# A change to a kernel

A Trainium2 kernel in raw Bass. Each change is traced through the code before it is run; then its result is given, and at the end why.

## The inputs

From the reference program:

~~~python
D_MODEL = 2048
BATCH = 1
SEQ = 256
DEPTH = 2
CHUNK = 64
D_MIX = D_MODEL
N_MIXERS = 4
GROUP_W = D_MIX // N_MIXERS
LRU_HEADS = 4
LRU_BLOCK = GROUP_W // LRU_HEADS
LRU_CONV = 4
LRU_C = 8.0
SCONV_W = 3
GLA_HEADS = 4
GLA_DK = GROUP_W // (2 * GLA_HEADS)
GLA_DV = GROUP_W // GLA_HEADS
GLA_RANK = 16
GLA_TAU = 16.0
ATT_HEADS = 4
ATT_HD = GROUP_W // ATT_HEADS
ATT_PREV_CHUNKS = 8
ATT_BAND = ATT_PREV_CHUNKS + 1
REL_CLIP = 256
N_GROUPS = 4
EXPERTS_PER_GROUP = 4
N_EXPERTS = N_GROUPS * EXPERTS_PER_GROUP
TOP_K = 2
D_EXPERT = D_MODEL // 4
LN_EPS = 1e-5
RMS_EPS = 1e-6
DN_ALPHA = (2 * DEPTH) ** 0.25
DN_BETA = (8 * DEPTH) ** -0.25
IN_SPLITS = (GROUP_W, GROUP_W,
             GROUP_W, GROUP_W, GROUP_W,
             GLA_HEADS * GLA_DK, GLA_HEADS * GLA_DK, GROUP_W, GROUP_W, GLA_RANK,
             GROUP_W, GROUP_W, GROUP_W)
D_IN = sum(IN_SPLITS)
SPLIT_POINTS = tuple(int(p) for p in np.cumsum(IN_SPLITS)[:-1])
~~~

The reference program's inputs, by name, type and shape:

~~~text
x: float32 [1, 256, 2048]
ln0_g: float32 [2048]
ln0_b: float32 [2048]
w_in: float32 [2, 2048, 5648]
conv_a_w: float32 [2, 4, 512]
conv_a_b: float32 [2, 512]
lru_wa: float32 [2, 4, 128, 128]
lru_ba: float32 [2, 512]
lru_wx: float32 [2, 4, 128, 128]
lru_bx: float32 [2, 512]
lru_lam: float32 [2, 512]
conv_b_w: float32 [2, 3, 512]
gla_wa2: float32 [2, 16, 256]
gla_ba2: float32 [2, 256]
gla_norm_w: float32 [2, 512]
att_rel_bias: float32 [2, 4, 513]
w_out: float32 [2, 2048, 2048]
ln1_g: float32 [2, 2048]
ln1_b: float32 [2, 2048]
w_rg: float32 [2, 2048, 4]
b_rg: float32 [2, 4]
w_re: float32 [2, 2048, 16]
b_re: float32 [2, 16]
w_gate: float32 [2, 16, 2048, 512]
w_up: float32 [2, 16, 2048, 512]
w_down: float32 [2, 16, 512, 2048]
ln2_g: float32 [2, 2048]
ln2_b: float32 [2, 2048]
~~~

## The kernel

This version passes the check below. Parts that the changes do not touch are left out, as marked.

~~~python
from contextlib import ExitStack
import itertools
import numpy as np
import concourse.bass as bass
from concourse import mybir
F32 = mybir.dt.float32
F32R = mybir.dt.float32r
I32 = mybir.dt.int32
U32 = mybir.dt.uint32
ALU = mybir.AluOpType
ACT = mybir.ActivationFunctionType
AX = mybir.AxisListType
P = 128
BLK = 32
KB = 256
BIG = 3.0e38
NEG = -1.0e30
W_IN = [("cqk", 2560), ("ax", 0), ("cv", 3072), ("dq", 4112), ("dk", 4624), ("cg", 3584), ("dv", 5136),
        ("ag", 512), ("bc", 1536), ("bh", 2048), ("bb", 1024)]
TOKEN_MAJOR = ("cv", "dv")
C_A = 4096
RANK = 16
MIX_K = (8, 0, 12, 4)
ROWS = {"conv_a_w": (0, 16), "conv_a_b": (16, 4), "lru_ba": (20, 4), "lru_bx": (24, 4), "lru_lam": (28, 4),
        "conv_b_w": (32, 12), "gla_ba2": (44, 2), "gla_norm_w": (46, 4)}
NROWS = 50
class Signal:
    def __init__(self, sem, per_layer):
        self.sem, self.per_layer = sem, per_layer
    def at(self, layer, k):
        return layer * self.per_layer + k
def trunk(nc, x, ln0_g, ln0_b, w_in, conv_a_w, conv_a_b, lru_wa, lru_ba, lru_wx, lru_bx, lru_lam, conv_b_w,
          gla_wa2, gla_ba2, gla_norm_w, att_rel_bias, w_out, ln1_g, ln1_b, w_rg, b_rg, w_re, b_re,
          w_gate, w_up, w_down, ln2_g, ln2_b, out):
    _, T, D = x.shape
    L, E = w_gate.shape[0], w_gate.shape[1]
    F = w_gate.shape[3]
    KD = D // P
    KF = F // P
    NT = T // P
    CH = 64
    HEADS = 4
    G = w_rg.shape[2]
    NR = G + E
    NB_MAX = 2 * T // BLK + E
    N_IN = len(W_IN)
    N_OUT = D // 512
    NQ = 4 * (N_IN + N_OUT)
    UNITS = 6
    AHEAD = 3
    SLOTS = 9
    PER_E = 6
    FIXED = 2
    assert NQ % UNITS == 0 and T == 256 and D == 2048 and F == 512
    ALPHA = float((2 * L) ** 0.25)
    LN_EPS, RMS_EPS = 1e-5, 1e-6
    LRU_C, TAU = 8.0, 16.0
    ctx = ExitStack()
    with ctx:
        def sb(name, shape, dt=F32):
            return ctx.enter_context(nc.sbuf_tensor(name, shape, dt))
        def semaphore(name):
            return ctx.enter_context(nc.semaphore(name))
        def signal(name, per_layer):
            return Signal(semaphore(name), per_layer)
        h = sb("h", [P, NT, D])
        room_at = (nc.sbuf_base + 31) // 32 * 32
        room = sb("room", [P, 184 * KB])
        ring_at, arena_at = room_at, room_at + 96 * 1024
        SLOT_KIB = (64, 80, 112, 0, 16, 128, 32, 48, 96)
        def part(name, shape, at):
            return nc.alloc_sbuf_tensor_at(name, shape, F32R, offset=at)
        def area(kib, words):
            return room[:, (96 + kib) * KB:(96 + kib) * KB + words]
        def unit(kib):
            return area(kib, 1024)
        def late(kib, words):
            return room[:, (64 + kib) * KB:(64 + kib) * KB + words]
        def blocks(ap, n):
            return ap.rearrange("p (b t) -> p b t", b=n)
# ... lines 81 to 110 left out
        gain_1 = area(56, D)
# ... lines 112 to 119 left out
        shift_rows = area(54, 512)
# ... lines 121 to 130 left out
        ident, ones, before, anti = sb("ident", [P, P]), sb("ones", [P, P]), sb("before", [P, P]), sb("anti", [P, P])
# ... lines 132 to 148 left out
        def small(at, shape):
            n = int(np.prod(shape))
            ap = area(83, 512)[:, at:at + n]
            if len(shape) == 2:
                return ap.rearrange("p (a b) -> p a b", b=shape[1])
            return ap.rearrange("p (a b c) -> p a b c", b=shape[1], c=shape[2])
        def early(at, shape):
            ap = xe[:, at:at + int(np.prod(shape))]
            if len(shape) == 3:
                return ap.rearrange("p (a b c) -> p a b c", b=shape[1], c=shape[2])
            return ap.rearrange("p (a b c d) -> p a b c d", b=shape[1], c=shape[2], d=shape[3])
# ... lines 160 to 164 left out
        M = small(294, (3, NT, 16))
# ... lines 166 to 173 left out
        over = sb("over", [P, 16, T // BLK - 1])
        carry = sb("carry", [P, 1])
        tabi = sb("tabi", [P, 6, 16], I32)
        first_key = sb("first_key", [P, 16])
        ps = ctx.enter_context(nc.psum_tensor("ps", [P, 8, 512], F32))
        def banks(b, n):
            return ps[:, b:b + n, :].rearrange("p b n -> p (b n)")
        def w_raw(i):
            return room[:, i * 2048:i * 2048 + 2048].rearrange("p (k n) -> p k n", k=4)
        def slot_words(u):
            at = SLOT_KIB[u % SLOTS] * KB
            return room[:, at:at + 4096]
        def unit_gu(u):
            return slot_words(u).rearrange("p (m k n) -> p m k n", m=2, k=4)
        def unit_down(u):
            return slot_words(u).rearrange("p (f n) -> p f n", f=2)
        w_loaded = [semaphore(f"w_loaded_{i}") for i in range(UNITS)]
        w_rounded, w_split, w_used = (signal(n, NQ) for n in ("w_rounded", "w_split", "w_used"))
        unit_loaded = [semaphore(f"unit_loaded_{s}") for s in range(SLOTS)]
        x_loaded = [[semaphore(f"x_loaded_{t}{i}") for i in range(2)] for t in range(NT)]
        par_loaded, lnc_loaded, lnc0_loaded = semaphore("par_loaded"), semaphore("lnc_loaded"), semaphore("lnc0_loaded")
        mask_ready = signal("mask_ready", 1)
        small_loaded, bias_loaded = signal("small_loaded", 16 * 5), signal("bias_loaded", 16)
        pads_ready = semaphore("pads_ready")
        router_loaded = signal("router_loaded", 16 * 4)
        lru_loaded = signal("lru_loaded", 16 * 2)
        gb_in_loaded = semaphore("gb_in_loaded")
        gb1_loaded = signal("gb1_loaded", 32)
        stored = semaphore("stored")
        consts = semaphore("consts")
        par_T, par_ready = semaphore("par_T"), semaphore("par_ready")
        sp_in, sp_exp, cs_ready = semaphore("sp_in"), semaphore("sp_exp"), semaphore("cs_ready")
        eps_ready = semaphore("eps_ready")
        sc_last, last_added, std_last = (
            signal("sc_last", 4 * NT), signal("last_added", 4 * NT), signal("std_last", NT))
        var_ready, std_ready = semaphore("var_ready"), semaphore("std_ready")
        xn_ready = [semaphore(f"xn_ready_{t}") for t in range(NT)]
        xnT_done, hT_act, hT_dve = (semaphore(n) for n in ("xnT_done", "hT_act", "hT_dve"))
        h_ready = semaphore("h_ready")
# ... lines 213 to 224 left out
        u_ready, gates_done, gates_free, at_ready, om_ready, mult_ready, lru_done = (
            signal(n, 1) for n in ("u_ready", "gates_done", "gates_free", "at_ready", "om_ready", "mult_ready",
                                   "lru_done"))
        mixb_ready = signal("mixb_ready", 2)
        mix_rounded, mix_split = signal("mix_rounded", 4), signal("mix_split", 4)
# ... lines 230 to 232 left out
        fold_ready = semaphore("fold_ready")
        logits_done, ex_in, ex_ready, m_ready, ranks_done, tab_ready = (
            signal(n, 1) for n in ("logits_done", "ex_in", "ex_ready", "m_ready", "ranks_done", "tab_ready"))
        rows_zero, hk_ready = signal("rows_zero", 1), signal("hk_ready", NT)
        weighed_ready, place_done, y_rest = semaphore("weighed_ready"), semaphore("place_done"), semaphore("y_rest")
        tab_first = signal("tab_first", 1)
        first_hot, first_gathered, first_rows, first_turned = (
            signal(n, 1) for n in ("first_hot", "first_gathered", "first_rows", "first_turned"))
        hot_ready, xrow_done, xrow_ready, xT_done, xe_ready, gu_done, sg_ready, hm_ready, hmT_done, hmT_ready = (
            semaphore(n) for n in ("hot_ready", "xrow_done", "xrow_ready", "xT_done", "xe_ready", "gu_done",
                                   "sg_ready", "hm_ready", "hmT_done", "hmT_ready"))
        y_done, y_ready, place_ready, sc_done, added = (
            semaphore(n) for n in ("y_done", "y_ready", "place_ready", "sc_done", "added"))
        gu_quarter, y_half = [semaphore(f"gu_quarter_{i}") for i in range(3)], semaphore("y_half")
        block = ctx.enter_context(nc.Block())
        def expert_row(eng, row, e):
            lo, hi = {0: (1, T // BLK), 1: (0, 4096), 2: (0, E - 1), 3: (1, 4096), 4: (E, NB_MAX), 5: (E - 1, 4096)}[row]
            return eng.value_load(tabi[0:1, row, bass.ds(e, 1)], min_val=lo, max_val=hi)
        def bank_order(head):
            return (head % 2) * 2 + head // 2
        def load_parameters(eng, l):
            for name, ap in (("conv_a_w", conv_a_w), ("conv_b_w", conv_b_w)):
                r0, n = ROWS[name]
                eng.dma_start(par_rows[l * NROWS + r0:l * NROWS + r0 + n, :],
                              ap[l].rearrange("k (b c) -> (k b) c", c=P)).then_inc(par_loaded, 16)
            for name, ap in (("conv_a_b", conv_a_b), ("lru_ba", lru_ba), ("lru_bx", lru_bx), ("lru_lam", lru_lam),
                             ("gla_ba2", gla_ba2), ("gla_norm_w", gla_norm_w)):
                r0, n = ROWS[name]
                eng.dma_start(par_rows[l * NROWS + r0:l * NROWS + r0 + n, :],
                              ap[l].rearrange("(b c) -> b c", c=P)).then_inc(par_loaded, 16)
        @block.sync
        def _(eng):
            def load_quarter(l, n):
                s, q = n // 4, n % 4
                if s < N_IN:
                    c0 = W_IN[s][1]
                    src = w_in[l, :, c0:c0 + 512].rearrange("(p k) n -> p k n", k=KD)[:, 4 * q:4 * q + 4, :]
                else:
                    c0, k0 = (s - N_IN) * 512, MIX_K[q]
                    src = w_out[l, :, c0:c0 + 512].rearrange("(k p) n -> p k n", p=P)[:, k0:k0 + 4, :]
                if n >= UNITS:
                    eng.wait_ge(w_used.sem, w_used.at(l, n - UNITS + 1))
                eng.dma_start(w_raw(n % UNITS), src).then_inc(w_loaded[n % UNITS], 16)
            def load_entry(l):
                if l:
                    last_block = expert_row(eng, 3, E - 1)
                    eng.wait_ge(gu_done, last_block)
                for n in range(2):
                    load_quarter(l, n)
                if l:
                    eng.wait_ge(y_done, last_block)
                for n in range(2, UNITS):
                    load_quarter(l, n)
                if l == 0:
                    for v in range(2 * L):
                        for m in range(2):
                            src = ((ln1_g, ln1_b), (ln2_g, ln2_b))[v % 2][m][v // 2]
                            eng.dma_start(lnc[:, v + 1, m, :], src.rearrange("(p k) -> p k", k=KD)).then_inc(lnc_loaded, 16)
                    for m in range(1, L):
                        load_parameters(eng, m)
                eng.wait_ge(pads_ready, l + 1)
                for c in range(4):
                    eng.dma_start(c_wa2[32 * c:32 * c + RANK, :], gla_wa2[l]).then_inc(small_loaded.sem, 16)
                eng.dma_start(c_wca[:, :, 0:RANK], w_in[l, :, C_A:C_A + RANK].rearrange("(p k) n -> p k n", k=KD)
                              ).then_inc(small_loaded.sem, 16)
                load_vectors(*((ln0_g, ln0_b) if l == 0 else (ln2_g[l - 1], ln2_b[l - 1])))
            def load_vectors(g, b):
                for m, v in enumerate((g, b)):
                    eng.dma_start(gb_in[:, m, :], v.rearrange("(o n) -> o n", o=1).to_broadcast([P, D])
                                  ).then_inc(gb_in_loaded, 16)
            for t in range(NT):
                for i in range(2):
                    eng.dma_start(h[:, t, 1024 * i:1024 * i + 1024], x[0, t * P:t * P + P, 1024 * i:1024 * i + 1024]
                                  ).then_inc(x_loaded[t][i], 16)
            load_entry(0)
            for l in range(L):
                for m, w in enumerate((lru_wa, lru_wx)):
                    eng.dma_start(r_w[:, m, :, :], w[l].rearrange("h i j -> i h j")).then_inc(lru_loaded.sem, 16)
                for n in range(UNITS, 18):
                    load_quarter(l, n)
                eng.wait_ge(gsc_done.sem, gsc_done.at(l, 1))
                rb = att_rel_bias[l]
                src = bass.AP(tensor=rb.tensor, offset=rb.offset + P + 1,
                              ap=[[1, P], [att_rel_bias.shape[2], HEADS], [1, T]])
                eng.dma_start(blocks(a_H, HEADS), src).then_inc(bias_loaded.sem, 16)
                for n in range(18, 40):
                    load_quarter(l, n)
                eng.wait_ge(att_pT.sem, att_pT.at(l, 1))
                eng.dma_start(wr[:, :, 0:G], w_rg[l].rearrange("(p k) g -> p k g", k=KD)).then_inc(router_loaded.sem, 16)
                eng.dma_start(wr[:, :, G:NR], w_re[l].rearrange("(p k) g -> p k g", k=KD)).then_inc(router_loaded.sem, 16)
                eng.dma_start(br[:, 0:G], b_rg[l:l + 1].to_broadcast([P, G])).then_inc(router_loaded.sem, 16)
                eng.dma_start(br[:, G:NR], b_re[l:l + 1].to_broadcast([P, E])).then_inc(router_loaded.sem, 16)
                for n in range(40, NQ):
                    load_quarter(l, n)
                eng.wait_ge(mix_split.sem, mix_split.at(l, 4))
                def weights(w, e):
                    if e < FIXED:
                        return w[l, e]
                    return w.rearrange("l e a b -> (l e) a b")[bass.ds(l * E + number, 1)].rearrange("o a b -> (o a) b")
                for u in range(PER_E * E):
                    e, i = u // PER_E, u % PER_E
                    if u == SLOTS:
                        eng.wait_ge(rows_zero.sem, rows_zero.at(l, 1))
                        eng.dma_start(gain_1, ln1_g[l:l + 1].to_broadcast([P, D])).then_inc(gb1_loaded.sem, 16)
                        eng.dma_start(shift_rows[0:P:BLK, :], ln1_b[l].rearrange("(c n) -> c n", c=4)).then_inc(gb1_loaded.sem, 16)
                    if e == FIXED and i == 0:
                        eng.wait_ge(tab_ready.sem, tab_ready.at(l, 1))
                    if e >= FIXED and i == 0:
                        number = expert_row(eng, 2, e)
                    if u >= SLOTS:
                        if u == SLOTS:
                            eng.wait_ge(tab_first.sem, tab_first.at(l, 1))
                        if u == SLOTS or (u - SLOTS) % PER_E == 0:
                            last_block = expert_row(eng, 3, (u - SLOTS) // PER_E)
                        eng.wait_ge((*gu_quarter, gu_done, y_half, y_done)[(u - SLOTS) % PER_E], last_block)
                    elif u == 2:
                        eng.wait_ge(w_used.sem, w_used.at(l, 4 * N_IN))
                    elif u == 3:
                        eng.wait_ge(w_used.sem, w_used.at(l, NQ - 4))
                    elif u == 4:
                        eng.wait_ge(w_used.sem, w_used.at(l, NQ - 2))
                    elif u == 6:
                        eng.wait_ge(w_used.sem, w_used.at(l, NQ))
                    if i < 4:
                        for m, w in enumerate((w_gate, w_up)):
                            src = weights(w, e).rearrange("(p k) n -> p k n", k=KD)
                            eng.dma_start(unit_gu(u)[:, m], src[:, 4 * i:4 * i + 4, :]).then_inc(unit_loaded[u % SLOTS], 16)
                    else:
                        src = weights(w_down, e).rearrange("(k p) n -> p k n", p=P)
                        for f in range(2):
                            eng.dma_start(unit_down(u)[:, f, :], src[:, 2 * (i - 4) + f, :]
                                          ).then_inc(unit_loaded[u % SLOTS], 16)
                if l + 1 < L:
                    load_entry(l + 1)
                else:
                    eng.wait_ge(y_done, expert_row(eng, 3, E - 1))
                    load_vectors(ln2_g[l], ln2_b[l])
            eng.wait_ge(h_ready, NT * L + 1)
            eng.dma_start(out[0, 0:P, :], h[:, 0, :]).then_inc(stored, 16)
            for i in range(2):
                sl = slice(i * D // 2, (i + 1) * D // 2)
# ... lines 374 to 376 left out
        def var_count(n, t):
            return NT * ((n + 1) // 2) + t + 1
        @block.gpsimd
        def _(eng):
# ... lines 381 to 408 left out
            def affine(vectors):
                for t in range(NT):
                    eng.tensor_tensor(h[:, t, :], h[:, t, :], vectors[:, 0, :], ALU.mult)
                eng.drain()
                for t in range(NT):
                    eng.tensor_tensor(h[:, t, :], h[:, t, :], vectors[:, 1, :], ALU.add).then_inc(h_ready, 1)
            for l in range(L):
# ... lines 416 to 419 left out
                eng.wait_ge(gb_in_loaded, 32 * (l + 1))
                eng.wait_ge(w_used.sem, w_used.at(l, 21))
                affine(gb_in)
                if l + 1 < L:
# ... lines 424 to 427 left out
        def _(eng):
            def round_w(l, n):
                if n >= 4:
                    eng.wait_ge(w_used.sem, w_used.at(l, n - 3))
                eng.wait_ge(w_loaded[n % UNITS], 16 * (l * (NQ // UNITS) + n // UNITS + 1))
                eng.activation(w_hi[n % 4][:], w_raw(n % UNITS), ACT.Copy).then_inc(w_rounded.sem, 1)
            def root(n, t):
                eng.wait_ge(var_ready, var_count(n, t))
                eng.activation(rstd[:, t, 0:1], rstd[:, t, 1:2], ACT.Sqrt).then_inc(std_ready, 1)
            def transposed(n, c, dst):
                eng.wait_ge(xnT_done, n // 2 * 8 + c + 1)
                for k in (2 * c, 2 * c + 1):
                    last = eng.activation(dst[:, k, :], ps[:, c, (k % 2) * T:(k % 2) * T + T], ACT.Identity,
                                          bias=lnc[:, n, 1, k:k + 1], scale=lnc[:, n, 0, k:k + 1])
                last.then_inc(hT_act, 1)
            def entry(l):
                def rounded(q, k0=0):
                    if k0 != 0 or q > 0:
                        eng.wait_ge(hT_dve, 4 * l + q + 1)
                    k = slice(4 * q + k0, 4 * q + (4 if q else k0 + 2))
                    eng.activation(hT_hi[:, k, :], hT[:, k, :], ACT.Copy).then_inc(hT_rounded.sem, 1)
# ... lines 449 to 466 left out
            for m, v in enumerate((ln0_g, ln0_b)):
                eng.dma_start(lnc[:, 0, m, :], v.rearrange("(p k) -> p k", k=KD)).then_inc(lnc0_loaded, 16)
            load_parameters(eng, 0)
            eng.drain().then_inc(added, 16)
# ... lines 471 to 475 left out
            for l in range(L):
                def rounds(first, end):
                    for n in range(first, end):
                        round_w(l, n)
                def evacuate(s, dst, func=ACT.Copy, scale=1.0):
                    b = 2 * (s % 2)
                    eng.wait_ge(w_used.sem, w_used.at(l, 4 * s + 4))
                    for i in range(2):
                        eng.activation(dst[:, i * 512:i * 512 + 512], ps[:, b + i, :], func, scale=scale
                                       ).then_inc(z_evac.sem, 1)
# ... lines 486 to 569 left out
                def round_mix(k):
                    eng.activation(mix_hi[k][:], mixT[:, k:k + 4, :], ACT.Copy).then_inc(mix_rounded.sem, 1)
                round_mix(8)
                evacuate(8, b_c)
                rounds(39, 41)
                eng.wait_ge(lru_done.sem, lru_done.at(l, 1))
                round_mix(0)
                rounds(41, 43)
                evacuate(9, b_h)
                rounds(43, 47)
                eng.wait_ge(w_used.sem, w_used.at(l, 4 * N_IN))
                round_mix(12)
                eng.wait_ge(mixb_ready.sem, mixb_ready.at(l, 2))
                round_mix(4)
                rounds(47, NQ)
                def half_evac(t, b):
                    eng.wait_ge(half_turned.sem, half_turned.at(l, 4 * t + b + 1))
                    eng.activation(hT_r[:, 4 * b:4 * b + 4, t * P:t * P + P], ps[:, 4 - 4 * t + b, :], ACT.Copy
                                   ).then_inc(hr_act.sem, 1)
                def logits_evac(t):
                    eng.wait_ge(lgp_done.sem, lgp_done.at(l, t + 1))
                    eng.activation(lgp[:, t * P:t * P + P], ps[:, 4, t * P:t * P + P], ACT.Copy).then_inc(lgp_ready.sem, 1)
                def by_features(t):
                    eng.activation(h_k[:, t], h[:, t, :].rearrange("a (p k) -> a k p", k=KD), ACT.Copy
                                   ).then_inc(hk_ready.sem, 1)
# ... lines 595 to 606 left out
                def copy_of(done, count, dst, b, ready):
                    eng.wait_ge(done, count)
                    eng.activation(dst, ps[:, b, 0:dst.shape[1]], ACT.Copy).then_inc(ready, 1)
# ... lines 610 to 640 left out
        def _(eng):
            def turn(n, early):
                def part(c, t):
                    for k in (2 * c, 2 * c + 1):
                        o = (k % 2) * T + t * P
                        last = eng.transpose(ps[:, c, o:o + P], h[:, t, k:D:KD], ident[:])
                    return last
# ... lines 648 to 655 left out
            def keep_busy(n, bank):
                for _ in range(n):
                    eng.matmul(ps[:, bank, 0:P], ones[:], ident[:], start=True, stop=True)
            def after_turn(n):
                eng.wait_ge(hT_act, 2 * n + 1)
                keep_busy(6, 0)
# ... lines 662 to 665 left out
            for l in range(L):
                def project(s, first, end):
# ... lines 668 to 670 left out
                    for q in range(first, end):
# ... lines 672 to 674 left out
                        for ks, o in itertools.product(parts, range(2 if name in TOKEN_MAJOR else 4)):
                            if s == 0 and o == 0:
                                eng.wait_ge(hT_split.sem, hT_split.at(l, q + 2 if q else ks[0] // 2 + 1))
                            for k in ks:
                                kk = 4 * q + k
                                hi, lo = w_hi[n % 4][:, k, :], w_lo[n % UNITS][:, k, :]
                                for j, (x_, w_) in enumerate(((hT_hi, hi), (hT_hi, lo), (hT_lo, hi))):
# ... lines 682 to 685 left out
                                    else:
                                        last = eng.matmul(ps[:, b + o // 2, (o % 2) * T:(o % 2) * T + T],
                                                          w_[:, o * P:o * P + P], x_[:, kk, :],
                                                          start=opens and o % 2 == 0, stop=ends and o % 2 == 1)
                        last.then_inc(w_used.sem, 1)
                project(0, 0, 4)
                if l == 0:
# ... lines 693 to 798 left out
                def turn_half(t):
                    eng.wait_ge(xn_ready[t], 2 * l + 2)
                    for b in range(4):
                        for k in range(4):
                            last = eng.transpose(ps[:, 4 - 4 * t + b, k * P:k * P + P], h[:, t, 4 * b + k:D:KD], ident[:])
                        last.then_inc(half_turned.sem, 1)
                def router(t):
                    eng.wait_ge(hr_act.sem, hr_act.at(l, 4 + 2 * t))
                    if t:
                        eng.wait_ge(hr_dve.sem, hr_dve.at(l, 2))
                    for k in range(KD):
                        c = 32 * (k % 4)
                        last = eng.matmul(ps[c:c + 32, 4, t * P:t * P + P], wr[:, k, :], hT_r[:, k, t * P:t * P + P],
                                          start=(k < 4), stop=(k >= KD - 4), tile_position=(0, c))
                    last.then_inc(lgp_done.sem, 1)
                    eng.wait_ge(lgp_ready.sem, lgp_ready.at(l, t + 1))
                    return eng.matmul(ps[:, 5, t * NR:t * NR + NR], lgp[:, t * P:t * P + P], fold[:, 0:NR],
                                      start=True, stop=True)
                for c in range(N_OUT):
                    s = N_IN + c
                    b = 2 * (s % 2)
                    if c == 0:
                        eng.wait_ge(z_evac.sem, z_evac.at(l, 2 * (N_IN - 1)))
                    elif c >= 2:
                        eng.wait_ge(res_add.sem, res_add.at(l, 2 * (c - 2) + 2))
                    def half(q, t):
                        n, k0 = 4 * s + q, MIX_K[q]
                        if t == 0:
                            eng.wait_ge(w_split.sem, w_split.at(l, n + 1))
                        for k in range(4):
                            hi, lo = w_hi[n % 4][:, k, :], w_lo[n % UNITS][:, k, :]
                            for j, (m, w) in enumerate(((mix_hi[k0], hi), (mix_hi[k0], lo), (mix_lo[k0], hi))):
                                last = eng.matmul(ps[:, b + t, :], m[:, k, t * P:t * P + P], w,
                                                  start=(q == 0 and k == 0 and j == 0), stop=(q == 3 and k == 3 and j == 2))
                        return last
                    if c < N_OUT - 1:
                        for q in range(4):
                            if c == 0:
                                eng.wait_ge(mix_split.sem, mix_split.at(l, q + 1))
                            elif c == 1 and q == 0:
                                eng.wait_ge(mixb_ready.sem, mixb_ready.at(l, 2))
                            half(q, 0)
                            half(q, 1).then_inc(w_used.sem, 1)
                    else:
                        for q in range(4):
                            last = half(q, 0)
                        last.then_inc(out_first.sem, 1)
                        for q in range(4):
                            if q == 3:
                                turn_half(0)
                            half(q, 1).then_inc(w_used.sem, 1)
                    if c == 1:
                        eng.wait_ge(wr_ready.sem, wr_ready.at(l, 1))
# ... lines 852 to 860 left out
                eng.matmul(ps[:, 1, 32:48], ones[:], M[:, 2, 0, :], start=False, stop=False)
                eng.matmul(ps[:, 1, 32:48], ones[:], M[:, 2, 1, :], start=False, stop=True).then_inc(ranks_done.sem, 1)
                keep_busy(4, 7)
                def gather(ready, count, done):
                    eng.wait_ge(ready, count)
                    for t in range(NT):
                        for c in range(4):
                            r0 = BLK * c
                            last = eng.matmul(ps[r0:r0 + BLK, 3, :], hot[:, t, :],
                                              h_k[:, t, 4 * c:4 * c + 4, :],
                                              start=(t == 0), stop=(t == NT - 1), tile_position=(0, r0))
                    last.then_inc(done, 1)
                def turn_rows(ready, count, done):
                    eng.wait_ge(ready, count)
                    for q in range(4):
                        last = eng.transpose(ps[:, 3, q * P:q * P + P], xrow[:, q * P:q * P + P], ident[:])
                    last.then_inc(done, 1)
                def scatter_rows(bank, c, t):
                    r0 = BLK * c
                    for i, y in enumerate((y_hi, y_lo)):
                        last = eng.matmul(ps[:, bank, :], place[r0:r0 + BLK, t * P:t * P + P], y[r0:r0 + BLK, :],
                                          start=(i == 0), stop=(i == 1), tile_position=(r0, 0))
                    return last
                def scatter(g, t):
                    if t == 0:
                        eng.wait_ge(place_ready, g + l + 1)
                        eng.wait_ge(y_rest, g + 1)
                    for c in range(4):
                        r0 = BLK * c
                        eng.wait_ge(added, g * 8 + 4 * t + c + 13)
                        scatter_rows(4 + c, c, t).then_inc(sc_done, 1)
# ... lines 892 to 898 left out
                    for t in range(NT):
                        for c in range(4):
                            r0 = BLK * c
                            last = eng.matmul(ps[r0:r0 + BLK, 1, P + T:P + T + 1], weighed[:, t, :], ones[:, 0:1],
                                              start=(t == 0), stop=(t == 1), tile_position=(0, r0))
                    last.then_inc(place_done, 1)
                def expert_block(g, first_unit, period):
                    def loaded(u):
                        per_layer = len(range(u % SLOTS, PER_E * E, SLOTS))
                        eng.wait_ge(unit_loaded[u % SLOTS], period * 64 + 32 * (per_layer * l + u // SLOTS + 1))
                    eng.wait_ge(xe_ready, g + 1)
                    for i in range(4):
                        u = first_unit + i
                        loaded(u)
                        for k in range(4):
                            x0 = (4 * k + i) * BLK
                            for c in range(4):
                                r0 = BLK * c
                                last = eng.matmul(ps[r0:r0 + BLK, 0, 0:2 * P], xe[:, x0:x0 + BLK],
                                                  unit_gu(u)[:, :, k, c * P:c * P + P],
                                                  start=(i == 0 and k == 0), stop=(i == 3 and k == 3), tile_position=(0, r0))
                        if i < 3:
                            last.then_inc(gu_quarter[i], 1)
                    last.then_inc(gu_done, 1)
                    gather(hot_ready, g + 1, xrow_done)
                    scatter(g, 0)
                    eng.wait_ge(hm_ready, g + 1)
                    eng.transpose(ps[:, 1, 0:P], hmid, ident[:]).then_inc(hmT_done, 1)
                    turn_rows(xrow_ready, g + 1, xT_done)
                    eng.wait_ge(hmT_ready, g + 1)
                    for f in range(KF):
                        u = first_unit + 4 + f // 2
                        if f % 2 == 0:
                            loaded(u)
                        for c in range(4):
                            r0 = BLK * c
                            last = eng.matmul(ps[r0:r0 + BLK, 2, :], hmT[:, BLK * f:BLK * f + BLK],
                                              unit_down(u)[:, f % 2, c * 512:c * 512 + 512],
                                              start=(f == 0), stop=(f == KF - 1), tile_position=(0, r0))
                        if f == 1:
                            last.then_inc(y_half, 1)
                            scatter(g, 1)
                            place_block(g)
                    last.then_inc(y_done, 1)
                eng.wait_ge(hk_ready.sem, hk_ready.at(l, NT))
                gather(first_hot.sem, first_hot.at(l, 1), first_gathered.sem)
                eng.wait_ge(tab_first.sem, tab_first.at(l, 1))
                g0, nb = expert_row(eng, 1, 0), expert_row(eng, 4, 0)
                turn_rows(first_rows.sem, first_rows.at(l, 1), first_turned.sem)
                def expert(e, first_unit, period):
                    if first_unit == PER_E * FIXED:
                        eng.wait_ge(tab_ready.sem, tab_ready.at(l, 1))
                    n, g1 = expert_row(eng, 0, e), expert_row(eng, 1, e)
                    with eng.Fori(0, n) as j:
                        expert_block(g1 + j, first_unit, period)
                with eng.Fori(0, E // 3) as period:
                    for i in range(3):
                        expert(period * 3 + i, PER_E * i, period)
                expert(E - 1, PER_E * (E - 1), 0)
                eng.wait_ge(place_ready, g0 + nb + l + 1)
                eng.wait_ge(y_rest, g0 + nb + 1)
                for t in range(NT):
                    for c in range(4):
                        r0 = BLK * c
                        if t == 0:
                            eng.wait_ge(added, (g0 + nb) * 8 + c + 13)
                        scatter_rows(4 - 4 * t + c, c, t).then_inc(sc_last.sem, 1)
# ... lines 966 to 971 left out
        def _(eng):
            def tt(o, a, b, op):
                return eng.tensor_tensor(o, a, b, op)
            def ts(o, a, s1, s2, op0, op1=None):
                return eng.tensor_scalar(o, a, s1, s2, op0, op1) if op1 is not None else eng.tensor_scalar(o, a, s1, None, op0)
            def split_w(l, n):
                eng.wait_ge(w_rounded.sem, w_rounded.at(l, n + 1))
                tt(w_lo[n % UNITS][:], w_raw(n % UNITS), w_hi[n % 4][:].bitcast(F32), ALU.subtract
                   ).then_inc(w_split.sem, 1)
            def variance(t, eps):
                eng.drain()
                eng.bn_aggr(mv[:, t, :], stats[:, t, :, :].rearrange("p c s -> p (c s)"))
                eng.drain()
                ts(rstd[:, t, 1:2], mv[:, t, 1:2], eps, None, ALU.add).then_inc(var_ready, 1)
            def normalize(n, t):
                eng.wait_ge(std_ready, var_count(n, t))
                eng.reciprocal(rstd[:, t, 1:2], rstd[:, t, 0:1])
                eng.drain()
                ts(h[:, t, :], h[:, t, :], mv[:, t, 0:1], rstd[:, t, 1:2], ALU.subtract, ALU.mult).then_inc(xn_ready[t], 1)
            def transposed(n, c, dst):
                eng.wait_ge(xnT_done, n // 2 * 8 + c + 1)
                for k in (2 * c, 2 * c + 1):
                    last = ts(dst[:, k, :], ps[:, c, (k % 2) * T:(k % 2) * T + T], lnc[:, n, 0, k:k + 1],
                              lnc[:, n, 1, k:k + 1], ALU.mult, ALU.add)
                last.then_inc(hT_dve, 1)
            def entry(l):
                def rest(q, k0=0):
                    eng.wait_ge(hT_rounded.sem, hT_rounded.at(l, q + 2 if q else k0 // 2 + 1))
                    k = slice(4 * q + k0, 4 * q + (4 if q else k0 + 2))
                    tt(hT_lo[:, k, :], hT[:, k, :], hT_hi[:, k, :].bitcast(F32), ALU.subtract).then_inc(hT_split.sem, 1)
# ... lines 1002 to 1032 left out
            def softplus():
# ... lines 1034 to 1054 left out
                ts(cs[:], s3, LRU_C, None, ALU.mult)
                ts(csn[:], s3, -LRU_C, None, ALU.mult).then_inc(cs_ready, 1)
            eng.wait_ge(consts, 1)
            eng.tensor_reduce(fold[:], ident[:].rearrange("p (c n) -> p n c", c=4), AX.X, ALU.add).then_inc(fold_ready, 1)
# ... lines 1059 to 1062 left out
            for l in range(L):
                def splits(first, end):
                    for n in range(first, end):
                        split_w(l, n)
                def column(name, i):
                    return par[:, l, ROWS[name][0] + i:ROWS[name][0] + i + 1]
# ... lines 1069 to 1108 left out
                def tap(d):
                    for b in range(4):
                        last = eng.scalar_tensor_tensor(u[:, b, d:T], xin[:, b, 0:T - d],
                                                        column("conv_a_w", (3 - d) * 4 + b), u[:, b, d:T],
                                                        ALU.mult, ALU.add)
                    return last
# ... lines 1115 to 1193 left out
                def rest_mix(n, k):
                    eng.wait_ge(mix_rounded.sem, mix_rounded.at(l, n))
                    tt(mix_lo[k][:], mixT[:, k:k + 4, :], mix_hi[k][:].bitcast(F32), ALU.subtract
                       ).then_inc(mix_split.sem, 1)
# ... lines 1198 to 1224 left out
                def residual(c, t):
                    sl = h[:, t, c * 512:c * 512 + 512]
                    eng.scalar_tensor_tensor(sl, sl, ALPHA, ps[:, 2 * ((N_IN + c) % 2) + t, :], ALU.mult, ALU.add
                                             ).then_inc(res_add.sem, 1)
                    eng.drain()
                    eng.bn_stats(stats[:, t, c, :], sl)
                for c in range(N_OUT - 1):
                    splits(49 + 4 * c, min(51 + 4 * c, NQ))
                    eng.wait_ge(w_used.sem, w_used.at(l, 4 * (N_IN + c) + 4))
                    residual(c, 0)
                    splits(51 + 4 * c, min(52 + 4 * c, NQ))
# ... lines 1236 to 1253 left out
                normalize(2 * l + 1, 0)
                eng.wait_ge(w_used.sem, w_used.at(l, NQ))
                residual(N_OUT - 1, 1)
                variance(1, LN_EPS)
# ... lines 1258 to 1262 left out
                eng.wait_ge(lgp_done.sem, lgp_done.at(l, NT))
                eng.memset(shift_rows, 0.0).then_inc(rows_zero.sem, 1)
                eng.wait_ge(logits_done.sem, logits_done.at(l, 1))
                tt(lg.rearrange("p t r e -> p t (r e)"), ps[:, 5, 0:NT * NR].rearrange("p (t n) -> p t n", t=NT),
# ... lines 1267 to 1318 left out
                eng.scalar_tensor_tensor(tabi[:, 5, 0:1], total[:, 0, :], 1.0, carry[:], ALU.subtract, ALU.add
                                         ).then_inc(tab_first.sem, 1)
                tt(sorted_by, key.rearrange("p (o n) -> p o n", o=1).to_broadcast([P, 16, 16]),
                   key.rearrange("p (e o) -> p e o", o=1).to_broadcast([P, 16, 16]), ALU.is_gt)
# ... lines 1323 to 1325 left out
                def take_rows(done, count):
                    g_, b_ = (lnc[:, 2 * l + 1, i, :].rearrange("p (c q o) -> p q c o", q=4, o=1).to_broadcast([P, 4, 4, BLK])
                              for i in range(2))
                    x4 = xe.rearrange("p (q c s) -> p q c s", q=4, c=4)
                    eng.wait_ge(done, count)
                    tt(x4, ps[:, 3, :].rearrange("p (q c s) -> p q c s", q=4, c=4), g_, ALU.mult)
                    eng.drain()
                    tt(x4, x4, b_, ALU.add).then_inc(xe_ready, 1)
# ... lines 1334 to 1345 left out
                def slots(iota_):
                    return tt(hot_2[:], iota_.rearrange("p (o u s) -> p o u s", o=1, u=1).to_broadcast([P, 2, NT, BLK]),
                              pos12.to_broadcast([P, 2, NT, BLK]), ALU.is_equal)
                def mark():
                    slots(block_iota)
                    eng.drain()
                    tt(hot, hot_2[:, 0], hot_2[:, 1], ALU.add).then_inc(hot_ready, 1)
                    ts(block_iota, block_iota, float(BLK), None, ALU.add)
                    eng.drain()
                def rest(g):
                    eng.wait_ge(y_ready, g + 1)
                    eng.scalar_tensor_tensor(y_lo[:], ps[:, 2, :], slot_weight, y_hi[:].bitcast(F32), ALU.mult, ALU.subtract
                                             ).then_inc(y_rest, 1)
                def weigh():
                    slots(place_iota)
                    eng.drain()
                    tt(marked, hot_2[:, 0], hot_2[:, 1], ALU.add)
                    eng.drain()
                    tt(hot_2[:], hot_2[:], wts.to_broadcast([P, 2, NT, BLK]), ALU.mult)
                    ts(place_iota, place_iota, float(BLK), None, ALU.add)
                    eng.drain()
                    tt(weighed, hot_2[:, 0], hot_2[:, 1], ALU.add).then_inc(weighed_ready, 1)
# ... lines 1368 to 1378 left out
                def add_block(g, t):
                    for c in range(4):
                        eng.wait_ge(sc_done, g * 8 + 4 * t + c + 1)
                        sl = h[:, t, c * 512:c * 512 + 512]
                        tt(sl, sl, ps[:, 4 + c, :], ALU.add).then_inc(added, 1)
                def hidden(g):
                    eng.wait_ge(sg_ready, g + 1)
                    tt(hmid, sgate, ps[:, 0, P:2 * P], ALU.mult).then_inc(hm_ready, 1)
                eng.wait_ge(gb1_loaded.sem, gb1_loaded.at(l, 32))
                eng.wait_ge(hk_ready.sem, hk_ready.at(l, NT))
                tt(h[:, 0, :], h[:, 0, :], gain_1, ALU.mult)
                eng.tensor_copy(y_hi[:], shift_rows)
                eng.drain()
                tt(y_lo[:], shift_rows, y_hi[:].bitcast(F32), ALU.subtract)
                ts(place[:], slot_of[:].to_broadcast([P, T]), 0.0, None, ALU.is_equal).then_inc(place_ready, 1)
                eng.wait_ge(tab_first.sem, tab_first.at(l, 1))
                g0, nb = expert_row(eng, 1, 0), expert_row(eng, 4, 0)
                tt(carry[:], carry[:], total[:, 0, :], ALU.add)
# ... lines 1397 to 1411 left out
                eng.tensor_copy(tabi[:, 0:3, FIXED:], tabf[:, :, FIXED:])
                tt(tabi[:, 3, FIXED:], tabf[:, 0, FIXED:], tabf[:, 1, FIXED:], ALU.add).then_inc(tab_ready.sem, 1)
                with eng.Fori(0, nb - 1) as j:
                    g = g0 + j
# ... lines 1416 to 1457 left out
                                             ).then_inc(h_ready, 1)
_INS = ['x', 'ln0_g', 'ln0_b', 'w_in', 'conv_a_w', 'conv_a_b', 'lru_wa', 'lru_ba', 'lru_wx', 'lru_bx', 'lru_lam',
        'conv_b_w', 'gla_wa2', 'gla_ba2', 'gla_norm_w', 'att_rel_bias', 'w_out', 'ln1_g', 'ln1_b', 'w_rg', 'b_rg',
        'w_re', 'b_re', 'w_gate', 'w_up', 'w_down', 'ln2_g', 'ln2_b']
def kernel(**inputs):
    import numpy as _np
    import concourse.bacc as _bacc
    from concourse import mybir as _mybir
    from concourse.bass_utils import run_bass_kernel_spmd as _run
    nc = _bacc.Bacc("TRN2", target_bir_lowering=False, num_devices=1)
    arrays, args = {}, []
    for name in _INS:
        a = _np.ascontiguousarray(inputs[name])
        arrays[f"in_{name}_dram"] = a
        args.append(nc.dram_tensor(f"in_{name}_dram", a.shape, _mybir.dt.from_np(a.dtype), kind="ExternalInput").ap())
    args.append(nc.dram_tensor("out_0_dram", inputs["x"].shape, _mybir.dt.float32, kind="ExternalOutput").ap())
    trunk(nc, *args)
    r = _run(nc, [arrays], core_ids=[0])
    return r.results[0]["out_0_dram"]
~~~

## The check

Each version is built for the chip and then run in the instruction-level simulator with its race detector on. The run must end, and the outputs must be finite and agree with the reference within bounds. A version can fail by a data race, a semaphore race, a deadlock, NaN or inf, wrong values, a read of memory that it has not written, or a refusal by the build. The simulator fills memory that was never written with NaN and refuses most reads of bytes that still belong to an earlier tile.

## Change 1, to the kernel above

~~~diff
--- before.py
+++ after.py
@@ -48,9 +48,10 @@
     NQ = 4 * (N_IN + N_OUT)
     UNITS = 6
     AHEAD = 3
-    SLOTS = 9
+    SLOTS = 10
     PER_E = 6
     FIXED = 2
+    AHEAD_OF = {24: 0, 44: 1, 54: 2, 57: 3}
     assert NQ % UNITS == 0 and T == 256 and D == 2048 and F == 512
     ALPHA = float((2 * L) ** 0.25)
     LN_EPS, RMS_EPS = 1e-5, 1e-6
@@ -66,8 +67,9 @@
         h = sb("h", [P, NT, D])
         room_at = (nc.sbuf_base + 31) // 32 * 32
         room = sb("room", [P, 184 * KB])
+        spare = sb("spare", [P, 16 * KB])
         ring_at, arena_at = room_at, room_at + 96 * 1024
-        SLOT_KIB = (64, 80, 112, 0, 16, 128, 32, 48, 96)
+        SLOT_KIB = (None, 64, 80, 112, 0, 16, 128, 32, 48, 96)
         def part(name, shape, at):
             return nc.alloc_sbuf_tensor_at(name, shape, F32R, offset=at)
         def area(kib, words):
@@ -181,8 +183,8 @@
         def w_raw(i):
             return room[:, i * 2048:i * 2048 + 2048].rearrange("p (k n) -> p k n", k=4)
         def slot_words(u):
-            at = SLOT_KIB[u % SLOTS] * KB
-            return room[:, at:at + 4096]
+            at = SLOT_KIB[u % SLOTS]
+            return spare[:] if at is None else room[:, at * KB:at * KB + 4096]
         def unit_gu(u):
             return slot_words(u).rearrange("p (m k n) -> p m k n", m=2, k=4)
         def unit_down(u):
@@ -296,6 +298,49 @@
                 eng.dma_start(c_wca[:, :, 0:RANK], w_in[l, :, C_A:C_A + RANK].rearrange("(p k) n -> p k n", k=KD)
                               ).then_inc(small_loaded.sem, 16)
                 load_vectors(*((ln0_g, ln0_b) if l == 0 else (ln2_g[l - 1], ln2_b[l - 1])))
+            expert_regs = {}
+            def weights(w, l, e):
+                if e < FIXED:
+                    return w[l, e]
+                return w.rearrange("l e a b -> (l e) a b")[bass.ds(l * E + expert_regs["number"], 1)
+                                                           ].rearrange("o a b -> (o a) b")
+            def load_unit(l, u):
+                e, i = u // PER_E, u % PER_E
+                if u == SLOTS:
+                    eng.wait_ge(rows_zero.sem, rows_zero.at(l, 1))
+                    eng.dma_start(gain_1, ln1_g[l:l + 1].to_broadcast([P, D])).then_inc(gb1_loaded.sem, 16)
+                    eng.dma_start(shift_rows[0:P:BLK, :], ln1_b[l].rearrange("(c n) -> c n", c=4)).then_inc(gb1_loaded.sem, 16)
+                if e == FIXED and i == 0:
+                    eng.wait_ge(tab_ready.sem, tab_ready.at(l, 1))
+                if e >= FIXED and i == 0:
+                    expert_regs["number"] = expert_row(eng, 2, e)
+                if u >= SLOTS:
+                    if u == SLOTS:
+                        eng.wait_ge(tab_first.sem, tab_first.at(l, 1))
+                    if u == SLOTS or (u - SLOTS) % PER_E == 0:
+                        expert_regs["last_block"] = expert_row(eng, 3, (u - SLOTS) // PER_E)
+                    eng.wait_ge((*gu_quarter, gu_done, y_half, y_done)[(u - SLOTS) % PER_E], expert_regs["last_block"])
+                elif u == 1:
+                    eng.wait_ge(lru_done.sem, lru_done.at(l, 1))
+                elif u == 2:
+                    eng.wait_ge(mix_split.sem, mix_split.at(l, 4))
+                elif u == 3:
+                    eng.wait_ge(w_used.sem, w_used.at(l, 4 * N_IN))
+                elif u == 4:
+                    eng.wait_ge(w_used.sem, w_used.at(l, NQ - 4))
+                elif u == 5:
+                    eng.wait_ge(w_used.sem, w_used.at(l, NQ - 2))
+                elif u == 7:
+                    eng.wait_ge(w_used.sem, w_used.at(l, NQ))
+                if i < 4:
+                    for m, w in enumerate((w_gate, w_up)):
+                        src = weights(w, l, e).rearrange("(p k) n -> p k n", k=KD)
+                        eng.dma_start(unit_gu(u)[:, m], src[:, 4 * i:4 * i + 4, :]).then_inc(unit_loaded[u % SLOTS], 16)
+                else:
+                    src = weights(w_down, l, e).rearrange("(k p) n -> p k n", p=P)
+                    for f in range(2):
+                        eng.dma_start(unit_down(u)[:, f, :], src[:, 2 * (i - 4) + f, :]
+                                      ).then_inc(unit_loaded[u % SLOTS], 16)
             def load_vectors(g, b):
                 for m, v in enumerate((g, b)):
                     eng.dma_start(gb_in[:, m, :], v.rearrange("(o n) -> o n", o=1).to_broadcast([P, D])
@@ -317,6 +362,8 @@
                 eng.dma_start(blocks(a_H, HEADS), src).then_inc(bias_loaded.sem, 16)
                 for n in range(18, 40):
                     load_quarter(l, n)
+                    if n in AHEAD_OF:
+                        load_unit(l, AHEAD_OF[n])
                 eng.wait_ge(att_pT.sem, att_pT.at(l, 1))
                 eng.dma_start(wr[:, :, 0:G], w_rg[l].rearrange("(p k) g -> p k g", k=KD)).then_inc(router_loaded.sem, 16)
                 eng.dma_start(wr[:, :, G:NR], w_re[l].rearrange("(p k) g -> p k g", k=KD)).then_inc(router_loaded.sem, 16)
@@ -324,44 +371,10 @@
                 eng.dma_start(br[:, G:NR], b_re[l:l + 1].to_broadcast([P, E])).then_inc(router_loaded.sem, 16)
                 for n in range(40, NQ):
                     load_quarter(l, n)
-                eng.wait_ge(mix_split.sem, mix_split.at(l, 4))
-                def weights(w, e):
-                    if e < FIXED:
-                        return w[l, e]
-                    return w.rearrange("l e a b -> (l e) a b")[bass.ds(l * E + number, 1)].rearrange("o a b -> (o a) b")
-                for u in range(PER_E * E):
-                    e, i = u // PER_E, u % PER_E
-                    if u == SLOTS:
-                        eng.wait_ge(rows_zero.sem, rows_zero.at(l, 1))
-                        eng.dma_start(gain_1, ln1_g[l:l + 1].to_broadcast([P, D])).then_inc(gb1_loaded.sem, 16)
-                        eng.dma_start(shift_rows[0:P:BLK, :], ln1_b[l].rearrange("(c n) -> c n", c=4)).then_inc(gb1_loaded.sem, 16)
-                    if e == FIXED and i == 0:
-                        eng.wait_ge(tab_ready.sem, tab_ready.at(l, 1))
-                    if e >= FIXED and i == 0:
-                        number = expert_row(eng, 2, e)
-                    if u >= SLOTS:
-                        if u == SLOTS:
-                            eng.wait_ge(tab_first.sem, tab_first.at(l, 1))
-                        if u == SLOTS or (u - SLOTS) % PER_E == 0:
-                            last_block = expert_row(eng, 3, (u - SLOTS) // PER_E)
-                        eng.wait_ge((*gu_quarter, gu_done, y_half, y_done)[(u - SLOTS) % PER_E], last_block)
-                    elif u == 2:
-                        eng.wait_ge(w_used.sem, w_used.at(l, 4 * N_IN))
-                    elif u == 3:
-                        eng.wait_ge(w_used.sem, w_used.at(l, NQ - 4))
-                    elif u == 4:
-                        eng.wait_ge(w_used.sem, w_used.at(l, NQ - 2))
-                    elif u == 6:
-                        eng.wait_ge(w_used.sem, w_used.at(l, NQ))
-                    if i < 4:
-                        for m, w in enumerate((w_gate, w_up)):
-                            src = weights(w, e).rearrange("(p k) n -> p k n", k=KD)
-                            eng.dma_start(unit_gu(u)[:, m], src[:, 4 * i:4 * i + 4, :]).then_inc(unit_loaded[u % SLOTS], 16)
-                    else:
-                        src = weights(w_down, e).rearrange("(k p) n -> p k n", p=P)
-                        for f in range(2):
-                            eng.dma_start(unit_down(u)[:, f, :], src[:, 2 * (i - 4) + f, :]
-                                          ).then_inc(unit_loaded[u % SLOTS], 16)
+                    if n in AHEAD_OF:
+                        load_unit(l, AHEAD_OF[n])
+                for u in range(4, PER_E * E):
+                    load_unit(l, u)
                 if l + 1 < L:
                     load_entry(l + 1)
                 else:
@@ -905,7 +918,7 @@
                 def expert_block(g, first_unit, period):
                     def loaded(u):
                         per_layer = len(range(u % SLOTS, PER_E * E, SLOTS))
-                        eng.wait_ge(unit_loaded[u % SLOTS], period * 64 + 32 * (per_layer * l + u // SLOTS + 1))
+                        eng.wait_ge(unit_loaded[u % SLOTS], period * 96 + 32 * (per_layer * l + u // SLOTS + 1))
                     eng.wait_ge(xe_ready, g + 1)
                     for i in range(4):
                         u = first_unit + i
@@ -951,9 +964,9 @@
                     n, g1 = expert_row(eng, 0, e), expert_row(eng, 1, e)
                     with eng.Fori(0, n) as j:
                         expert_block(g1 + j, first_unit, period)
-                with eng.Fori(0, E // 3) as period:
-                    for i in range(3):
-                        expert(period * 3 + i, PER_E * i, period)
+                with eng.Fori(0, E // 5) as period:
+                    for i in range(5):
+                        expert(period * 5 + i, PER_E * i, period)
                 expert(E - 1, PER_E * (E - 1), 0)
                 eng.wait_ge(place_ready, g0 + nb + l + 1)
                 eng.wait_ge(y_rest, g0 + nb + 1)
@@ -1464,7 +1477,7 @@
     import concourse.bacc as _bacc
     from concourse import mybir as _mybir
     from concourse.bass_utils import run_bass_kernel_spmd as _run
-    nc = _bacc.Bacc("TRN2", target_bir_lowering=False, num_devices=1)
+    nc = _bacc.Bacc("TRN2", target_bir_lowering=False, num_devices=1, dynamic_dma_scratch_size=1024)
     arrays, args = {}, []
     for name in _INS:
         a = _np.ascontiguousarray(inputs[name])
~~~

### Trace

1. The hunks, in order.
 - Constants: `SLOTS` goes 9 to 10, and `AHEAD_OF = {24: 0, 44: 1, 54: 2, 57: 3}` is new.
 - SBUF: a new `spare` [128, 4096] F32 is added. `SLOT_KIB` gains `None` at the front, so every old address moves up one index.
 - `slot_words`: index 0 gives `spare`, the others a slice of `room`.
 - Sync: the unit loop becomes `load_unit(l, u)`. The waits for units 2, 3, 4, 6 move to 3, 4, 5, 7. Unit 1 waits on `lru_done`, unit 2 on `mix_split`.
 - Sync: units 0 to 3 are issued among the quarters; the final loop is `range(4, 96)`.
 - PE: `period * 64` becomes `period * 96`, and the `Fori` runs `E // 5` periods of 5 experts.
 - Build: `dynamic_dma_scratch_size=1024`.

2. Space. `spare` is 4096 words, 16,384 bytes per partition. The known part is `h` 16,384, `room` 188,416, `spare` 16,384 and four [P, P] constants 2,048: 223,232 bytes. The Trainium skill's SBUF page gives 224 KiB active, 229,376 bytes, with 16 KiB normally taken as DMA-descriptor scratch. With 1,024 bytes of scratch, about 228,200 remain, so about 5,000 are left for the other tensors. Of those, `over` is 448, `tabi` 384, `first_key` 64 and `carry` 4 (before padding). The rest are declared in lines left out, so the total cannot be formed. The scratch serves GpSimd's DMAs; the printed DMAs are issued on `@block.sync` and by the engine that runs `activation`. Part of the GpSimd body is left out. Nothing printed fails here, but this stays unconfirmed.

3. Semaphore counts on `unit_loaded`. Each unit makes two DMAs of 16, so 32. With 96 units over 10 slots, slots 0 to 5 get 10 units per layer and slots 6 to 9 get 9; `len(range(u % SLOTS, 96, SLOTS))` gives these. One period is 30 units, 3 per slot, so 96. First trip: unit 0, period 0, layer 0 waits for 32. Middle: period 1, `first_unit` 12, `u` = 15 is real unit 45, the fifth of slot 5; 96 + 32 * 2 = 160 = 5 * 32. Last: expert 15 has `first_unit` 90 and period 0; unit 95 waits for 32 * 10 = 320. 3 * 5 + 1 = 16 experts. The counts agree.

4. Can a refill inside the loop overtake its reader? Unit `u` replaces `u - 10`. At u = 10 the row is read for expert 0 and the wait is `gu_quarter[0]`; at u = 14 it is index 4, `y_half`; at u = 15, `y_done`; at u = 16 the row for expert 1. At u = 94 the replaced unit is 84, expert 14, quarter 0. Each wait names the release of the unit replaced. `number` is set at `i == 0` for e >= 2, before its first use in `weights`. These refills are ordered.

5. Do the new positions in the queue deadlock? Unit 1 waits on `lru_done` after quarter 44 has been issued. The printed activation stream runs `rounds(39, 41)`, then waits on `lru_done`, so no rounding beyond quarter 40 is required of that stream first. Unit 2 waits for `mix_split` 4 after quarter 54; the last `round_mix(4)` comes before `rounds(47, NQ)`, so quarters up to 46 suffice there. Unit 3 wants `w_used` 44, and `load_quarter` of 57 has already waited for 52. No cycle appears in the printed lines.

6. Are the bytes free for the early loads? Unit 0 goes to `spare`, which no printed line uses otherwise. In layer 1 its previous tenant is unit 90, read in the gate-up part of expert 15; `load_entry` waits on `gu_done` before that. Unit 1 at 64 to 80 KiB is now released by `lru_done` instead of `mix_split` 4. Unit 2 at 80 to 96 KiB keeps `mix_split` 4, but is queued behind `w_used` 49 instead of 55. The tenants of both ranges are declared in lines left out, so neither is decided.

7. Units 4 to 9. Unit 4 at 0 to 16 KiB covers `w_raw(0)` and `w_raw(1)`, last used by quarters 54 and 55; it waits for `w_used` NQ - 4 = 56. Unit 5 at 16 to 32 KiB covers quarters 56 and 57 and waits for 58. Unit 7 at 32 KiB waits for 60. The shifted waits follow the shifted addresses, so the way in is ordered.

8. The other end of the same sharing: the next layer's quarters overwrite slots. Does the hand-over follow the shift? `load_entry(l)` for l = 1 is unchanged:
`last_block = expert_row(eng, 3, E - 1)`, `eng.wait_ge(gu_done, last_block)`, then `load_quarter(l, 0)` and `load_quarter(l, 1)`, and only then `eng.wait_ge(y_done, last_block)` and quarters 2 to 5. `load_quarter` waits on `w_used` only for `n >= UNITS`, so quarters 0 and 1 have no other wait.

9. The last tenants, by hand. Before the change, units 90 to 95 modulo 9 were indices 0 to 5: 64, 80, 112, 0, 16, 128 KiB. So 0 to 16 KiB held unit 93, the fourth gate-up quarter, finished at `gu_done`, and 16 KiB held unit 94, finished before `y_done`. After it, units 90 to 95 modulo 10 are again indices 0 to 5, but the addresses are spare, 64, 80, 112, 0, 16. Now 0 to 16 KiB holds unit 94, with i = 4: the first half of expert 15's `w_down`.

10. When is unit 94 read? In `expert_block`, `last.then_inc(gu_done, 1)` precedes `gather`, `scatter(g, 0)`, the wait on `hm_ready`, two groups of transposes and the wait on `hmT_ready`. Then f = 0 and f = 1 read `unit_down(u)` with u = 94, and f = 1 increments `y_half`. All of this follows the last `gu_done`.

11. Does anything else hold quarters 0 and 1 back? After unit 95 is issued (its wait concerns unit 85, `gu_done` of expert 14), the sync queue goes into `load_entry(1)`. Its only gate before the two DMAs is `gu_done` of the last block. `w_raw(0)` is words 0 to 2047 and `w_raw(1)` 2048 to 4095: exactly the 16 KiB of unit 94. The DMA writes are unordered with the PE's reads of `w_down`. They are not even ordered after unit 94's own load, since sync does not wait for it, and the Trainium skill's DMA page says DMAs through one engine are not ordered without a completion wait. The suspicion holds.

12. Weighing. The missing order stands on every schedule at the layer 0 to layer 1 hand-over, and L = 2 in the reference, so it is reached. The early unit 1 and the space sum remain undecided; the space sum would show at the build, but nothing printed shows an overflow. A detector should report the two quarter loads against unit 94's bytes before any value comparison. The forecast is a data race in SBUF.

Verdict before the run: it fails with a data race (chance of passing: 4 in 100).

### Result

The version failed with a data race.

~~~text
RaceCondition: Single-core race (core 0)
WRITE(room) without proper synchronization with prior op WRITE(room) that updates unit_loaded_4 to 304, but this WRITE only waited on unit_loaded_4 >= 288. Both are SDMA packets (numbered per (queue, engine) ring, over the whole run, in the order their producers registered them): prior is packets on HWDGE queue of SP (qSPDynamicHW) engines 0,1,2,3,4,5,6,7,8,9,10,11,12,13,14,15 (#284 on engine 0); current is packets on HWDGE queue of SP (qSPDynamicHW) engines 0,1,2,3,4,5,6,7,8,9,10,11,12,13,14,15 (#288 on engine 0): same ring (engine 0), but no packet from #284 up to (not including) #288 carrie [cut]
Prior Instruction I-1151 :  SP DMACopy wait:S[gu_quarter_0]>=R[SP_tmp_load_tabi_1141] out=[dt.float32@room_set:[[47104, 128], [1, 2048]], R64[SP_bcreg0_lo:SP_bcreg0_hi]] in=[dt.float32@in_w_down_dram_set:R[SP_tmp_1116][[2048, 128], [1, 2048]], R64[SP_bcreg0_lo:SP_bcreg0_hi]] queue=qSPDynamicHW mode=Copy oob_is_err=True cce_op=AluOpType.bypass single_packet=False ant_dge_precooked=True  update:S[unit_loaded_4]+=16
Current Instruction I-1178 :  SP DMACopy wait:S[gu_done]>=R[SP_tmp_load_tabi_1168] out=[dt.float32@room_set:[[47104, 128], [512, 4], [1, 512]]] in=[dt.float32@in_w_in_dram_set+11569664:[[90368, 128], [5648, 4], [1, 512]]] queue=qSPDynamicHW mode=Copy oob_is_err=True cce_op=AluOpType.bypass single_packet=False ant_dge_precooked=True  update:S[w_loaded_0]+=16
~~~

## Trying a fix

Steps 8 to 11 found it: I-1151 is the first half of unit 94, raising `unit_loaded_4` to 304; I-1178 is quarter 0, held only by `gu_done`. The message is cut at "carrie". A repair can hold quarters 0 and 1 until `y_half` of the last block.

~~~diff
--- before.py
+++ after.py
@@ -279,5 +279,5 @@
                 if l:
                     last_block = expert_row(eng, 3, E - 1)
-                    eng.wait_ge(gu_done, last_block)
+                    eng.wait_ge(y_half, last_block)
                 for n in range(2):
                     load_quarter(l, n)
~~~

PE raises `y_half` only after waiting for `unit_loaded_4` at 320 and after its matmuls on unit 94, so both the load and the reads come before quarters 0 and 1. Quarters 2 to 5 keep `y_done`, which covers unit 95. The last `y_half` needs nothing from layer 1, so no deadlock appears. No count or space changes. The risk left is a hand-over in lines left out. Chance of passing: 85 in 100.

The patched version passed the check.

The patched version passed: with `y_half` in the wait, both quarter loads come after unit 94's load and reads. That cures the fault and adds no more order than the bytes of unit 94, taken together, need; it gives up the overlap of quarters 0 and 1 with the last block's work between `gu_done` and `y_half`, and keeps the whole change. No further place to mend shows in the printed lines; for the hand-overs in lines left out, only the passed check speaks. The run was not on a chip.

## Why change 1 failed

Where PE reads a ring's tenants and the sync queue loads them, as here, the hand-over to the next load must wait for a signal that comes after the last tenant's load as well as its last read. The rule comes from the code and the message; the Trainium skill's DMA page adds that only the full count of a DMA's completion semaphore shows that its writes have landed.

Before the change unit 93, a gate-up unit, lay at 0 to 16 KiB (93 % 9 = 3), and the wait of `load_entry` covered it. A chip could read `w_in` data as `w_down` and give wrong values (not run).

The trace in hindsight. The forecast was right. Steps 8 to 11 decided it. The message names the write-write pair that step 11 adds last; the read pair is likely, not named.

Step 6, "instead of 55", is false: with NQ = 60, quarter 59 waits for 59 - 6 + 1 = 54. Step 11, "`gu_done` of expert 14", is false: unit 85 has (95 - 10) % 6 = 1, so unit 95 waits on `gu_quarter[1]`.

Steps 2 and 6 rested on left-out lines. The build accepted the space, since the run reached the race. The patched version keeps the `lru_done` wait of unit 1 and passed, so the check raises no objection to it; a chip is not run.

To carry over. When a ring's slot count or address table shifts, recompute which unit is the last tenant of every shared range, and check that the next user's wait is raised after that unit's load and last read, not just that the ring's own waits were renumbered.
